# A change to a kernel

A Trainium2 kernel in Tile. Each change is traced through the code before it is run; then its result is given, and at the end why.

## The inputs

From the reference program:

~~~python
D_MODEL = 1024
BATCH = 1
SEQ = 2048
DEPTH = 2
DEC_BATCH = 8
DEC_SEQ = 8
PAST_LEN = 4096
PAGE_SIZE = 128
N_A = DEPTH // 2
N_B = DEPTH - N_A
D_RNN = D_MODEL
N_RNN_BLOCKS = 8
RNN_BLOCK = D_RNN // N_RNN_BLOCKS
CONV_W = 4
RGLRU_C = 8.0
N_HEADS = 16
HEAD_DIM = D_MODEL // N_HEADS
D_ATTN = N_HEADS * HEAD_DIM
Q_BLOCK = 128
EPS = 1e-6
kernel_name = "hawk_fox_yoco_step"
_drawn_inputs = setup_inputs
def setup_inputs(seed: int = 0) -> dict:
    key = jax.random.key(seed)
    ks = list(jax.random.split(key, 32))
    f32 = jnp.float32
    n_pages = PAST_LEN // PAGE_SIZE
    n_used = DEC_BATCH * n_pages
    n_pool = n_used + n_used // 4
    nrm = lambda k, s, sc: jax.random.normal(k, s, f32) * sc
    x_prompt = nrm(ks[0], (BATCH, SEQ, D_MODEL), 1.0)
    x_sample = nrm(ks[1], (DEC_BATCH, DEC_SEQ, D_MODEL), 1.0)
    b_f = jax.random.uniform(ks[2], (N_HEADS,), f32, 1.0, 6.0)
    cache_k = nrm(ks[3], (n_pool, PAGE_SIZE, N_HEADS, HEAD_DIM), 1.0)
    cache_v = nrm(ks[4], (n_pool, PAGE_SIZE, N_HEADS, HEAD_DIM), 1.0)
    cache_logf = jax.nn.log_sigmoid(nrm(ks[5], (n_pool, PAGE_SIZE, N_HEADS), 1.0) + b_f)
    state_rnn = nrm(ks[6], (N_A, DEC_BATCH, D_RNN), 0.5)
    state_conv = nrm(ks[7], (N_A, DEC_BATCH, CONV_W - 1, D_RNN), 1.0)
    page_table = jax.random.permutation(ks[8], n_pool)[:n_used].reshape(DEC_BATCH, n_pages).astype(jnp.int32)
    p_lam = jax.random.uniform(ks[9], (N_A, D_RNN), f32, 0.9, 0.999)
    return {
        "x_prompt": x_prompt,
        "x_sample": x_sample,
        "cache_k": cache_k,
        "cache_v": cache_v,
        "cache_logf": cache_logf,
        "state_rnn": state_rnn,
        "state_conv": state_conv,
        "page_table": page_table,
        "a_pre_norm": 1.0 + nrm(ks[10], (N_A, D_MODEL), 0.05),
        "a_post_norm": 1.0 + nrm(ks[11], (N_A, D_MODEL), 0.05),
        "a_w_in": nrm(ks[12], (N_A, D_MODEL, 2 * D_RNN), D_MODEL ** -0.5),
        "a_conv_w": nrm(ks[13], (N_A, CONV_W, D_RNN), CONV_W ** -0.5),
        "a_conv_b": nrm(ks[14], (N_A, D_RNN), 0.02),
        "a_w_ga": nrm(ks[15], (N_A, N_RNN_BLOCKS, RNN_BLOCK, RNN_BLOCK), RNN_BLOCK ** -0.5),
        "a_b_ga": nrm(ks[16], (N_A, D_RNN), 0.1),
        "a_w_gx": nrm(ks[17], (N_A, N_RNN_BLOCKS, RNN_BLOCK, RNN_BLOCK), RNN_BLOCK ** -0.5),
        "a_b_gx": nrm(ks[18], (N_A, D_RNN), 0.1),
        "a_lambda": jnp.log(p_lam) - jnp.log1p(-p_lam),
        "a_w_out": nrm(ks[19], (N_A, D_RNN, D_MODEL), D_RNN ** -0.5),
        "kv_norm": 1.0 + nrm(ks[20], (D_MODEL,), 0.05),
        "w_kv": nrm(ks[21], (D_MODEL, 2 * D_ATTN + N_HEADS), D_MODEL ** -0.5),
        "b_f": b_f,
        "b_pre_norm": 1.0 + nrm(ks[22], (N_B, D_MODEL), 0.05),
        "b_post_norm": 1.0 + nrm(ks[23], (N_B, D_MODEL), 0.05),
        "b_w_in": nrm(ks[24], (N_B, D_MODEL, 2 * D_ATTN), D_MODEL ** -0.5),
        "b_w_out": nrm(ks[25], (N_B, D_ATTN, D_MODEL), D_ATTN ** -0.5),
    }
def setup_inputs(seed=0):
    import zlib
    import numpy as np
    out = dict(_drawn_inputs(seed))
    spreads = {}
    factors = {}
    for name, (base, spread) in spreads.items():
        noise = np.random.default_rng([zlib.crc32(name.encode()), seed]).standard_normal(out[name].shape)
        drawn = base * np.exp(spread * noise) if base else spread * noise
        out[name] = __import__('jax').numpy.asarray(drawn.astype(out[name].dtype))
    for name, factor in factors.items():
        out[name] = (out[name] * factor).astype(out[name].dtype)
    return out
~~~

## The kernel

This version passes the check below. Parts that the changes do not touch are left out, as marked.

~~~python
# ... lines 1 to 4 stand in the diff
from concourse.bass import ds
from concourse.masks import make_identity
from concourse._compat import with_exitstack
F32 = mybir.dt.float32
F32R = mybir.dt.float32r
I32 = mybir.dt.int32
AF = mybir.ActivationFunctionType
ALU = mybir.AluOpType
AX = mybir.AxisListType
PSUM = bass.MemoryType.PSUM
DRAM = bass.MemoryType.DRAM
P = 128
D = 1024
KB = 8
SEQ = 2048
DB = 8
DS = 8
NSAMP = DB * DS
H = 16
HD = 64
NPG = 32
NPOOL = 320
NEG = -1.0e30
EPS = 1e-6
RSQRT_MAGIC = 1597463007.0
# ... lines 30 to 38 stand in the diff
OG = 1
NQ = 5
class Turns:
    def __init__(self, nc, pattern):
        table = {"V": nc.vector, "G": nc.gpsimd, "A": nc.scalar}
        self.engines = [table[c] for c in pattern]
        self.i = 0
    def __call__(self):
        e = self.engines[self.i % len(self.engines)]
        self.i += 1
        return e
def f(ap):
    return ap.bitcast(F32)
@with_exitstack
def tile_hawk_fox(
    ctx: ExitStack,
    tc: tile.TileContext,
    x_prompt, x_sample, cache_k, cache_v, cache_logf, state_rnn, state_conv, page_table,
    a_pre_norm, a_post_norm, a_w_in, a_conv_w, a_conv_b, a_w_ga, a_b_ga, a_w_gx, a_b_gx,
    a_lambda, a_w_out, kv_norm, w_kv, b_f, b_pre_norm, b_post_norm, b_w_in, b_w_out,
    y_p, y_s, k_p, v_p, logf_p, rnn_p, conv_p, k_s, v_s, logf_s, rnn_s, conv_s,
):
    nc = tc.nc
    V, A, G, T, S = nc.vector, nc.scalar, nc.gpsimd, nc.tensor, nc.sync
    def cp(eng, out, in_):
        if eng is A:
            A.copy(out, in_)
        elif eng is G:
# ... lines 67 to 94 left out
    def super_chunks(sizes, width):
        assert sum(sizes) == SEQ
        return [SC(i, sum(sizes[:i]), n, width) for i, n in enumerate(sizes)]
    sca, scb = super_chunks(CHUNKS_A, 384), super_chunks(CHUNKS_B, 512)
# ... lines 99 to 101 left out
    for s in sca:
        s.oh, s.ol = ({c0: dt_(f"o{x}{s.i}_{c0}", [D, C]) for c0, C in s.groups} for x in "hl")
    xh_d, xl_d = dt_("xhd", [D, CHUNKS_B[2]]), dt_("xld", [D, CHUNKS_B[2]])
    og_d = [dt_(f"ogd{qc}", [D, 512]) for qc in range(SEQ // 512)]
    x1s_d = dt_("x1s", [NSAMP, D])
    x1_d = dt_("x1", [SEQ, D])
    kth_d, ktl_d = dt_("kth", [D, SEQ]), dt_("ktl", [D, SEQ])
    qth_d, qtl_d = dt_("qth", [D, SEQ]), dt_("qtl", [D, SEQ])
    sg_d = dt_("sgd", [D, SEQ])
    v_d = dt_("vd", [SEQ, D])
    nc_d = dt_("ncd", [H, 4, SEQ])
    ks_d, vs_d = dt_("ksd", [NSAMP, D]), dt_("vsd", [NSAMP, D])
    qs_d = dt_("qsd", [2, DB, 32, 4, KB, DS])
    c_d = dt_("cd", [DB, 2, P, NPG, 8])
# ... lines 116 to 138 left out
    pt1 = ct("pt1", [1, DB * NPG], I32)
    S.dma_start(pt1[:, :], page_table.rearrange("b p -> (b p)").rearrange("(o n) -> o n", o=1))
    def sbuf(es, name, side=None):
        return es.enter_context(tc.tile_pool(name=name, bufs=1, side=side, reuse_waits="tile"))
    def banks(es, name, n):
        return es.enter_context(tc.tile_pool(name=name, bufs=n, space=PSUM, reuse_waits="tile"))
# ... lines 145 to 150 left out
    def rsqrt(ss, m, scale, post=None, w=1):
# ... lines 152 to 154 left out
        for it in range(3):
# ... lines 156 to 161 left out
            if it == 2 and post is not None:
# ... lines 163 to 180 left out
    lin = ExitStack()
    psum["dec"] = banks(ctx, "psd", 2)
    psum["mm"] = banks(lin, "mm0", 6)
    def prologue():
        with tc.tile_pool(name="pro", bufs=1, side="right") as pro:
            rows = pro.tile([43, D], F32, name="rows")
            S.dma_start(rows[0:1, :], a_pre_norm)
            S.dma_start(rows[1:5, :], a_conv_w[0])
            S.dma_start(rows[5:6, :], a_conv_b)
            S.dma_start(rows[6:7, :], a_b_ga)
            S.dma_start(rows[7:8, :], a_b_gx)
            S.dma_start(rows[8:9, :], a_lambda)
            S.dma_start(rows[9:10, :], kv_norm.rearrange("(o d) -> o d", o=1))
            S.dma_start(rows[10:11, :], b_pre_norm)
            S.dma_start(rows[11:35, :], state_conv[0].rearrange("b j d -> (b j) d"))
            S.dma_start(rows[35:43, :], state_rnn[0])
            tp = mmp()
            for k in range(KB):
                T.transpose(tp[:, k * 43:(k + 1) * 43], rows[:, k * P:(k + 1) * P], ident[:43, :43])
# ... lines 200 to 214 left out
            S.dma_start(wf[:, :, :], w_kv[:, 2 * D:2 * D + H].rearrange("(k p) m -> p k m", p=P))
# ... lines 216 to 219 left out
    def cache_sums(pro):
# ... lines 221 to 226 left out
        for b4 in range(2):
# ... lines 228 to 235 left out
            yield
# ... lines 237 to 243 left out
            yield
            for h in range(H):
                V.tensor_tensor_scan(cs[:, h, :], ones[:, :], lg[:, :, h], pre[:, h:h + 1], op0=ALU.mult, op1=ALU.add)
                if h % 4 == 3:
                    yield
            cT = pro.tile([P, 4, 2, NPG, 8], F32, name="cT", tag="cT", bufs=1)
            for g in range(4):
# ... lines 251 to 256 left out
                yield
            for b in range(4):
                for hg in range(2):
                    S.dma_start(c_d[b4 * 4 + b, hg], cT[:, b, hg])
    class Later:
        def __init__(self):
            self.t, self.q = 0, []
        def after(self, d, fn):
            self.q.append((self.t + d, fn))
# ... lines 266 to 278 left out
    def mm3(ps, lh, ll, rh, rl, nk):
        for k in range(nk):
            T.matmul(ps, lh(k), rh(k), start=(k == 0), stop=False)
            T.matmul(ps, lh(k), rl(k), start=False, stop=False)
            T.matmul(ps, ll(k), rh(k), start=False, stop=(k == nk - 1))
    stage, wkeep = ExitStack(), ExitStack()
    wpool = {"st": sbuf(stage, "stage", "right"), "ns": 2}
    wkept = sbuf(wkeep, "slots")
    wslots = [(wkept, 0), (wkept, 1), (wkept, 2), (wpool["st"], 3)]
    def wtile(k):
        pool, i = wslots.pop(0)
        wslots.append((pool, i))
# ... lines 291 to 293 left out
    class Weights:
        def __init__(self, parts, g=None):
            self.parts, self.g = parts, g
            self.st, self.t = [], []
        def fetch(self):
            kh = len(self.st)
            st = wpool["st"].tile([P, 4, 256], F32, name="wst", tag="wst", bufs=wpool["ns"])
            for col, src in self.parts:
                w = src.shape[1]
                S.dma_start(st[:, :, col:col + w], src[kh * 512:(kh + 1) * 512].rearrange("(k p) m -> p k m", p=P))
            self.st.append(st)
        def split(self):
            kh = len(self.t)
            wh, wl = wtile(4)
            st = self.st[kh]
            if self.g is None:
                cp(A, wh, st[:, :, :])
                tt(w_l(), wl, st[:, :, :], f(wh), ALU.subtract)
            else:
                for k in range(4):
                    gk = gv[:, kh * 4 + k, self.g:self.g + 1]
                    A.activation(wh[:, k, :], st[:, k, :], AF.Copy, scale=gk)
                    V.scalar_tensor_tensor(wl[:, k, :], st[:, k, :], gk, f(wh[:, k, :]), op0=ALU.mult, op1=ALU.subtract)
            self.t.append((wh, wl))
        def ready(self):
            while len(self.t) < 2:
                if len(self.st) == len(self.t):
# ... lines 321 to 327 left out
    class Feed:
        def __init__(self, todo):
            self.todo = [Weights(*a) for a in todo]
        def fetch(self):
            w = self.todo[0] if self.todo else None
            if w and len(w.st) < min(2, len(w.t) + wpool["ns"]):
                w.fetch()
        def split(self):
            w = self.todo[0] if self.todo else None
            if w and len(w.t) < len(w.st):
# ... lines 338 to 340 left out
    class Out:
        def __init__(self, src, slots):
            self.src, self.slots = src, slots
            self.raw, self.t = [], []
# ... lines 345 to 347 left out
        def fetch(self):
            j, q = divmod(len(self.raw), 4)
            if j < 2:
                raw = wpool["st"].tile([P, 2, 512], F32, name="wst", tag="wst", bufs=wpool["ns"])
                S.dma_start(raw[:, :, :], self.src[q * 256:(q + 1) * 256, j * 512:(j + 1) * 512].rearrange("(k p) m -> p k m", p=P))
                self.raw.append(raw)
        def split(self, n):
            while len(self.t) < n:
# ... lines 356 to 360 left out
                raw = self.raw[i]
                cp(A, wh, raw[:, :, :])
                tt(V, wl, raw[:, :, :], f(wh), ALU.subtract)
                self.t.append((wh, wl))
# ... lines 365 to 371 left out
    def sumsq(pool, srcs, m):
        parts = small.tile([P, 2], F32, name="sq2", tag="sq2")
        for i, src in enumerate(srcs):
            junk = pool.tile([P, 512], mybir.dt.bfloat16, name="junk", tag="junk")
            A.activation(junk[:m, :], src[:m, :], AF.Square, accum_out=parts[:m, i:i + 1])
# ... lines 377 to 386 left out
    class Norm0:
        def __init__(self, s, pool):
            self.s, self.pool = s, pool
            self.apreB = pool.tile([P, D], F32, name="apreB")
            self.xts, self.n = [], 0
            self.load(0)
            S.dma_start(self.apreB[:, :], a_pre_norm.broadcast_to([P, D]))
            for i in range(1, A0_BUFS):
                self.load(i)
        def load(self, i):
            if i < len(self.s.tiles):
                col, m, samp, tok = self.s.tiles[i]
                xt = self.pool.tile([P, D], F32, name="xt", tag="xt", bufs=A0_BUFS)
                S.dma_start(xt[:m, :], xs_flat if samp else xp_flat[tok:tok + m])
                self.xts.append(xt)
        def norm(self, n):
# ... lines 403 to 418 left out
            r = rsqrt(ss[:, :w], P, 1.0 / D, w=w)
# ... lines 420 to 423 left out
        def turned(self, xh, xl, todo):
            while todo:
# ... lines 426 to 431 left out
                yield done
    def phase_a1(s, xh, xl, a0, feed, wk, out, then, begin):
# ... lines 434 to 436 left out
        def front(n, c0, C, ups, us, up, W):
            so = sm if c0 == 0 else 0
# ... lines 439 to 445 left out
            if so:
                us8 = uc[:, :sm].rearrange("p (b q) -> p b q", b=DB)
# ... lines 448 to 451 left out
                cp(G, st_s[:, n, 0:24].rearrange("p (b j) -> p b j", b=DB), us[:, :, DS:])
            if s is sca[-1] and c0 == s.groups[-1][0]:
# ... lines 454 to 459 left out
        def gates(n, c0, C, uc, uh, ul, gh, gl):
# ... lines 461 to 469 left out
        def decay(n, c0, C, uc, tr, ti):
            a = wk.tile([P, mh], F32, name="a", tag="a", bufs=4)
            if c0 == 0:
                ws[n] = wk.tile([P, s.cols], F32, name="w", tag="w", bufs=2)
            w = ws[n][:, c0:c0 + C]
# ... lines 475 to 480 left out
        def scan(n, c0, C, a, w, ti, tg):
            so = sm if c0 == 0 else 0
            tt(G, ti[:, :C], ti[:, :C], w, ALU.mult)
            h = w
            if so:
                for b in range(DB):
# ... lines 487 to 492 left out
            if s is sca[-1] and c0 == s.groups[-1][0]:
# ... lines 494 to 499 left out
            S.dma_start(s.oh[c0][n * P:(n + 1) * P, :], f(oh[:, :C]))
            S.dma_start(s.ol[c0][n * P:(n + 1) * P, :], f(ol[:, :C]))
        pend, ready, scans = None, [], []
        def gated():
            n, c0, C, uc, uh, ul, tg, gh, gl = pend
            return (*gates(n, c0, C, uc, uh, ul, gh, gl),)
        def decayed(tr, ti):
            n, c0, C, uc, uh, ul, tg, gh, gl = pend
            a, w = decay(n, c0, C, uc, tr, ti)
            ready.append((n, c0, C, a, w, ti, tg))
            if n == KB - 1:
                A.activation(w, w, AF.Sqrt, scale=0.25)
                scans.append(ready.pop())
# ... lines 513 to 517 left out
        for n in range(KB):
            W = feed.take()
            gst = wk.tile([P, 2, P], F32, name="gst", tag="gst")
            S.dma_start(gst[:, 0, :], a_w_ga[0, n])
            S.dma_start(gst[:, 1, :], a_w_gx[0, n])
            gh = wk.tile([P, 2, P], F32R, name="gh", tag="gh", bufs=2)
# ... lines 524 to 526 left out
            for gi, (c0, C) in enumerate(s.groups):
                while covered < c0 + C:
                    covered = next(a0)
                so = sm if c0 == 0 else 0
                tn = C - so
                rh, rl = (lambda k: xh[:, k, c0:c0 + C]), (lambda k: xl[:, k, c0:c0 + C])
# ... lines 533 to 537 left out
                if so:
                    us = wk.tile([P, DB, 3 + DS], F32, name="us", tag="us")
                    cp(G, us[:, :, 0:3], gv[:, n, 11:35].rearrange("p (b j) -> p b j", b=DB))
                    A.copy(us[:, :, 3:], ups[:, :sm].rearrange("p (b q) -> p b q", b=DB))
                A.copy(up[:, 3:3 + tn], ups[:, so:C])
                uc, uh, ul = front(n, c0, C, ups, us, up, W)
# ... lines 544 to 554 left out
                pend = (n, c0, C, uc, uh, ul, tg, gh, gl)
# ... lines 556 to 561 left out
                elif gi == 0:
                    feed.fetch()
                    feed.fetch()
                else:
                    feed.split()
# ... lines 567 to 573 left out
    def states(s, pool):
        for st, cnt, done in ((st_s, 32, s.i == 0), (st_p, 4, s is sca[-1])):
            if not done:
                continue
            for j in range(2):
# ... lines 579 to 581 left out
                for k in range(4):
                    T.transpose(ps[:cnt, k * P:(k + 1) * P], st[:, j * 4 + k, :], ident[:, :])
# ... lines 584 to 590 left out
    def phase_a2(s, out, pool, put):
        lds, yps = {}, {}
        def load(i):
# ... lines 594 to 598 left out
            c0 = max(lo for lo, _ in s.groups if lo <= col)
            for t, d in ((oh, s.oh[c0]), (ol, s.ol[c0])):
                S.dma_start(f(t[:, :, :m]), d[:, col - c0:col - c0 + m].rearrange("(k p) t -> p k t", p=P))
            xt = pool.tile([P, D], F32, name="xt", tag="xt", bufs=4)
# ... lines 603 to 609 left out
        def post(i):
# ... lines 611 to 613 left out
            x1 = pool.tile([P, D], F32, name="x1", tag="x1", bufs=2)
            ss = sumsq(pool, y, m)
            r = rsqrt(ss[:m], m, 0.25 / D, post=0.5)
# ... lines 617 to 622 left out
            r2 = rsqrt(ss[:m], m, 1.0 / D)
# ... lines 624 to 634 left out
                for t, d in ((th, xh_d), (tl, xl_d)):
                    S.dma_start(d[:, dst[0]:dst[0] + m].rearrange("(k p) t -> p k t", p=P), f(t[:, :, :m]))
        apostB = None
        jobs = [(0, 0), (1, 0), (0, 1), (1, 1)] + [(i, j) for i in range(2, len(s.tiles)) for j in range(2)]
        load(0)
        load(1)
        apostB = pool.tile([P, D], F32, name="apostB")
        S.dma_start(apostB[:, :], a_post_norm.broadcast_to([P, D]))
        yield 0
        later.after(5, lambda: states(s, pool))
        for n, (i, j) in enumerate(jobs):
            if n == 1:
                out.split(8)
            product(i, j)
            later.tick()
            if j == 1:
                post(i)
# ... lines 652 to 658 stand in the diff
            pool = sbuf(es, f"b_{s.i}")
            def logf():
                zf = pool.tile([H, mx], F32, name="zf", tag="zf")
                for c0, nn in s.groups:
                    ps = tpp("z")
                    mm3(ps[:H, :nn], lambda k: wfh[:, k, :], lambda k: wfl[:, k, :],
                        lambda k: xh[:, k, c0:c0 + nn], lambda k: xl[:, k, c0:c0 + nn], KB)
                    V.tensor_copy(zf[:, c0:c0 + nn], ps[:H, :nn])
                    yield
                zps = tpp("zt")
                for i, (col, m, samp, tok) in enumerate(s.tiles):
                    T.transpose(zps[:m, i * H:(i + 1) * H], zf[:, col:col + m], ident[:H, :H])
                z = pool.tile([P, nt, H], F32, name="z", tag="z")
                e = pool.tile([P, nt, H], F32, name="ze", tag="ze")
                lf = pool.tile([P, nt, H], F32, name="lf", tag="lf")
                if sm:
                    G.memset(z[:, 0, :], 0.0)
                for i, (col, m, samp, tok) in enumerate(s.tiles):
                    tt(V, z[:m, i, :], zps[:m, i * H:(i + 1) * H], bfB[:m, :], ALU.add)
                yield
                V.scalar_tensor_tensor(e[:], z[:], -1.0, z[:], op0=ALU.mult, op1=ALU.max)
                A.activation(e[:], e[:], AF.Exp, scale=-1.0)
                yield
# ... lines 682 to 684 left out
                yield
# ... lines 686 to 690 left out
                for g0 in range(0, len(pts), 4):
# ... lines 692 to 701 left out
                    yield
                V.tensor_scalar(cf[:, :n4], cf[:, :n4], -1.0, 0.0, op0=ALU.mult, op1=ALU.add)
                for j in range(3):
                    c = pool.tile([H, mx], F32R, name="cpart", tag="zf")
                    V.tensor_copy(c[:, :n4], cf[:, :n4])
                    S.dma_start(nc_d[:, j, s.t0:s.t0 + n4], f(c[:, :n4]))
                    if j < 2:
                        tt(V, cf[:, :n4], cf[:, :n4], f(c[:, :n4]), ALU.subtract)
                    yield
                if sm:
                    sample_c(pool, lf)
            forget = logf()
            def keys(grp, cc, fb):
                w = len(grp) * P
                ps = tpp("kt")
                for j, (kf, tok) in enumerate(grp):
                    T.transpose(ps[:, j * P:(j + 1) * P], kf[:, fb * P:(fb + 1) * P], ident[:, :])
                th = pool.tile([P, 512], F32R, name="kth", tag="fth", bufs=2)
                tl = pool.tile([P, 512], F32R, name="ktl", tag="ftl", bufs=2)
                evac_pair(th[:, :w], tl[:, :w], ps[:, :w])
                r0 = cc * 256 + fb * P
# ... lines 723 to 732 stand in the diff
                    mm3(ps[:m, :256], lambda k: xh[:, k, col:col + m], lambda k: xl[:, k, col:col + m],
                        W.h(0, 256), W.l(0, 256), KB)
                    kf = pool.tile([P, 256], F32, name="kf", tag="kf", bufs=nk)
                    A.copy(kf[:m, :], ps[:m, :256])
                    sl = slice(cc * 256, (cc + 1) * 256)
                    dst = (ks_flat if samp else kp_flat[tok:tok + m]) if isk else (vs_flat if samp else vp_flat[tok:tok + m])
# ... lines 739 to 744 stand in the diff
                            for fb in range(2):
                                later.after(2 + fb, lambda grp=kfs, cc=cc, fb=fb: keys(grp, cc, fb))
                            kfs = []
                    else:
                        S.dma_start(v_d[tok:tok + m, sl], kf[:m, :])
                    later.tick()
                    if i == nt - 1 or i == 0:
                        feed.fetch()
                    if i >= 1:
# ... lines 754 to 765 stand in the diff
                            lambda k: xh[:, k, c0:c0 + nn], lambda k: xl[:, k, c0:c0 + nn], KB)
# ... lines 767 to 773 stand in the diff
                            V.scalar_tensor_tensor(tl[:, :nn], ps[:, :nn], 0.125, f(th[:, :nn]),
                                                   op0=ALU.mult, op1=ALU.subtract)
                            S.dma_start(qth_d[r * P:(r + 1) * P, pt:pt + w], f(th[:, so:nn]))
                            S.dma_start(qtl_d[r * P:(r + 1) * P, pt:pt + w], f(tl[:, so:nn]))
                            if so:
                                for hl, t in ((0, th), (1, tl)):
                                    for qd in range(4):
                                        S.dma_start(qs_d[hl, :, :, qd, r, :].rearrange("b j q -> j b q"),
                                                    f(t[qd * 32:(qd + 1) * 32, :so]).rearrange("j (b q) -> j b q", b=DB))
                        else:
                            tg = pool.tile([P, 512], F32, name="tgb", tag="tgb", bufs=2)
                            A.activation(tg[:, :nn], ps[:, :nn], AF.Tanh, scale=0.5)
                            V.scalar_tensor_tensor(tg[:, :nn], tg[:, :nn], 1.0, ps[:, :nn], op0=ALU.add, op1=ALU.mult)
                            S.dma_start(sg_d[r * P:(r + 1) * P, pt:pt + w], tg[:, so:nn])
# ... lines 788 to 798 stand in the diff
    def sample_c(pool, lf):
        lb = pool.tile([NSAMP, NSAMP], F32, name="lb")
        G.memset(lb[:, :], 1.0)
        lb3 = lb[:, :].rearrange("p (b q) -> p b q", b=DB)
        G.affine_select(lb3, lb3, pattern=[[-DS, DB], [0, DS]], compare_op=ALU.is_ge, fill=0.0, base=0,
                        channel_multiplier=1)
        G.affine_select(lb3, lb3, pattern=[[DS, DB], [1, DS]], compare_op=ALU.is_ge, fill=0.0, base=0,
                        channel_multiplier=-1)
        ps = mmp("cn")
        T.matmul(ps[:NSAMP, :H], lb[:, :], lf[:NSAMP, 0, :], start=True, stop=True)
        cn = pool.tile([NSAMP, H], F32, name="cn")
        V.tensor_copy(cn[:, :], ps[:NSAMP, :H])
        S.dma_start(cn_d[:, :], cn[:, :])
    def drain(gen):
        for _ in gen:
            pass
    def chain(*gens):
        for g in gens:
            yield from g
    class Side:
        def __init__(self, gen):
            self.gen, self.spent, self.live = gen, 0.0, True
        def upto(self, cost):
            while self.live and self.spent < cost:
                try:
# ... lines 824 to 840 stand in the diff
        G.affine_select(maskN[:, :], maskN[:, :], pattern=[[1, DS]], compare_op=ALU.is_ge, fill=NEG, base=0,
                        channel_multiplier=-1)
        amask = pool.tile([P, 4], F32, name="amask")
        G.memset(amask[:, :], 0.0)
        for q in range(4):
            G.memset(amask[q * 32:(q + 1) * 32, q:q + 1], 1.0)
        sel = pool.tile([P, 64], F32, name="sel")
        tt(V, sel[:, :], ident[:, 0:64], ident[:, 64:128], ALU.add)
        qst = pool.tile([P, 4, 4, P], F32R, name="qst")
        G.memset(f(qst[:, :, :, :]), 0.0)
        last, qbs = [], {}
        def bank(name):
            return psum["dec"].tile([P, 512], F32, name=name, tag="d", bufs=2)
        def pages(cache, rows, b, hg, g):
            with ExitStack() as order:
                if len(last) >= 2:
                    order.enter_context(tc.issue_after(last[-2]))
                regs = nc.values_load_multi_w_load_instructions(
# ... lines 859 to 872 stand in the diff
            return out
        def fetch_q(b):
            qb = [pool.tile([P, 4, KB, DS], F32R, name=f"qb{hl}", tag=f"qb{hl}", bufs=2) for hl in range(2)]
            for hl in range(2):
                for a in range(4):
                    S.dma_start(f(qb[hl][a * 32:(a + 1) * 32]), qs_d[hl, b])
            qbs[b] = qb
        def place_q(b, hg, pr):
            qb = qbs[b]
            qv = qst[:, pr].rearrange("p x (a h l q) -> p x a h l q", a=4, h=2, l=2)
            for h2 in range(2):
                for hl in range(2):
                    G.tensor_tensor(
                        qv[:, h2 * 2:h2 * 2 + 2, :, h2, hl, :],
                        f(qb[hl][:, h2 * 2:h2 * 2 + 2, hg * 4 + pr, :]).unsqueeze(2).to_broadcast([P, 2, 4, DS]),
                        amask[:, :].unsqueeze(1).unsqueeze(3).to_broadcast([P, 2, 4, DS]), op=ALU.mult)
        def fetch_c(b, hg):
            ctl = pool.tile([P, NP1, 8], F32, name="ctl", tag="ctl")
            S.dma_start(ctl[:, :NPG, :], c_d[b, hg])
# ... lines 892 to 911 stand in the diff
                    o += n
                cp(A, kth[:, :npg, :], ktr[:, :npg, :])
                tt(k_l(), ktl[:, :npg, :], ktr[:, :npg, :], f(kth[:, :npg, :]), ALU.subtract)
                return kth, ktl
            def scores(g, pr, npg, kth, ktl):
                sp = bank("dS")
                for x in range(4):
                    xs = slice(x * 32, x * 32 + 32)
                    T.matmul(sp[:, :npg * 32], qst[:, pr, x, :], kth[:, :npg, xs], start=(x == 0), stop=False)
                    T.matmul(sp[:, :npg * 32], qst[:, pr, x, :], ktl[:, :npg, xs], start=False, stop=(x == 3))
                dl.after(1, lambda: merge(g, pr, npg, sp))
            def merge(g, pr, npg, sp):
                st = pool.tile([P, 9, 32], F32, name="dst", tag="dst", bufs=2)
                V.transpose(st[:, :npg, :].rearrange("p n x -> p (n x)"), sp[:, :npg * 32])
                sv = st[:, :npg, :].rearrange("p n (h l q) -> p n h l q", h=2, l=2)
                so = sx[:, g * 8:g * 8 + npg, pr * 16:(pr + 1) * 16].rearrange("p n (h q) -> p n h q", h=2)
                tt(V, so, sv[:, :, :, 0, :], sv[:, :, :, 1, :], ALU.add)
                if pr == 3:
                    sg_ = sx[:, g * 8:g * 8 + npg, :].rearrange("p n (h q) -> p n h q", h=8)
                    tt(G, sg_, sg_, ctl[:, g * 8:g * 8 + npg, :].unsqueeze(3).to_broadcast([P, npg, 8, DS]), ALU.subtract)
                    if npg > 8:
                        sn = sx[:, NPG, :].rearrange("p (h q) -> p h q", h=8)
                        tt(G, sn, sn, maskN[:, :].unsqueeze(1).to_broadcast([P, 8, DS]), ALU.add)
                    dl.after(1, lambda: V.tensor_reduce(
                        gmx[:, g, :], sx[:, g * 8:g * 8 + npg, :].rearrange("p n x -> p x n"), axis=AX.X, op=ALU.max))
            for g in range(4):
                raws = pages(cache_k, ks_d, b, hg, g)
                npg = sum(n for _, n in raws)
                for pr in range(4):
                    kth, ktl = prep(raws, npg, pr)
                    dl.after(2, lambda g=g, pr=pr, npg=npg, kth=kth, ktl=ktl: scores(g, pr, npg, kth, ktl))
                    dl.tick()
                    yield QK
            vraws = [pages(cache_v, vs_d, b, hg, 0)]
            while dl.q:
                dl.tick()
                yield HOP
            mx = pool.tile([P, 64], F32, name="dmx", tag="dmx")
            V.tensor_reduce(mx[:, :], gmx[:, :, :].rearrange("p g x -> p x g"), axis=AX.X, op=ALU.max)
            yield HOP
# ... lines 952 to 957 left out
            yield HOP
# ... lines 959 to 961 left out
            tt(V, sx[:, :, :], sx[:, :, :], mb[:, :].unsqueeze(1).to_broadcast([P, NP1, 64]), ALU.subtract)
            yield HOP
            A.activation(sx[:, :, :], sx[:, :, :], AF.Exp)
            yield HOP
            sm_ = pool.tile([P, 64], F32, name="dsm", tag="dsm")
            V.tensor_reduce(sm_[:, :], sx[:, :, :].rearrange("p n x -> p x n"), axis=AX.X, op=ALU.add)
            yield HOP
# ... lines 969 to 973 left out
            op, sx_ = bank("dO"), sx
            def products(i, n, raw, r):
                for d in range(n):
                    for a in range(2):
                        c = ((i + d) % 2 * 2 + a) * 32
                        T.matmul(op[c:c + 32, :256], sx_[:, i + d, a * 32:(a + 1) * 32], raw[:, r + d, a * 256:(a + 1) * 256],
                                 start=(i + d < 2), stop=(i + d >= NP1 - 2))
            nxt = turns[it + 1] if it + 1 < len(turns) else None
            i = 0
            for g in range(4):
                for raw, npg in (vraws[0] if g == 0 else pages(cache_v, vs_d, b, hg, g)):
                    for r in range(0, npg, 2):
                        n = min(2, npg - r)
                        dl.after(2, lambda i=i, n=n, raw=raw, r=r: products(i, n, raw, r))
                        if i == 2:
                            total()
                        if nxt and i == 4:
                            if nxt[1] == 0:
                                fetch_q(nxt[0])
                            ctl = fetch_c(*nxt)
                        if nxt and i >= 16 and i % 4 == 0 and i < 32:
                            place_q(nxt[0], nxt[1], (i - 16) // 4)
                        i += n
                        dl.tick()
                        yield n * PV
            dl.flush()
            def result(op=op, rb=rb, b=b, hg=hg):
                ob = pool.tile([P, 256], F32, name="ob", tag="ob")
                A.copy(ob[:, :], op[:, :256])
                def pick():
                    sp = bank("dres")
                    for pr in range(4):
                        T.matmul(sp[:, pr * 16:(pr + 1) * 16], ob[:, pr % 2 * P:(pr % 2 + 1) * P], sel[:, pr * 16:(pr + 1) * 16],
                                 start=True, stop=True)
                    for h2 in range(2):
# ... lines 1009 to 1011 left out
                        tt(V, oTs[hp, hg * 4:(hg + 1) * 4, b * DS:(b + 1) * DS], pv[:, :, h2, :], rv[:, :, h2, :], ALU.mult)
# ... lines 1013 to 1015 left out
    def attention(es):
        pool = sbuf(es, "att")
# ... lines 1018 to 1023 left out
        for i in range(NQ):
            qb = pool.tile([68, 512], F32R, name=f"qbt{i}")
            G.memset(f(qb[64:68, :]), 1.0)
            qbs.append(qb)
# ... lines 1028 to 1034 left out
        for i in range(2):
            vvs.append(pool.tile([P, 16, HD], F32, name=f"vvt{i}"))
# ... lines 1037 to 1050 left out
        def load_unit(u):
            h, qc = units[u]
            assert u < done[2] + NQ
# ... lines 1054 to 1059 left out
        def top(u, j, ck):
# ... lines 1061 to 1066 left out
            ps = ps3.tile([P, 512], F32, name="sx", tag="sx", bufs=2)
# ... lines 1068 to 1075 left out
        def tops(u):
# ... lines 1077 to 1079 left out
            def row():
                ps = ps3.tile([P, 512], F32, name="mps", tag="sx", bufs=2)
# ... lines 1082 to 1087 left out
        def finish(u, ops, acc):
            h, qc = units[u]
            pr, h2 = divmod(h, 2)
# ... lines 1091 to 1099 left out
            accs.append((qc, acc))
# ... lines 1101 to 1103 left out
            if u >= len(units) - 4:
                later.after(5, lambda oT=[oTs_[qc]]: norm(pr, sums, qc, 1, oT))
            elif u % 8 == 7:
                later.after(5, lambda oT=[oTs_[c] for c in range(4)]: norm(pr, sums, 0, 4, oT))
        def total(h2, sums, todo):
            ps = ps3.tile([P, 512], F32, name="tot", tag="sx", bufs=2)
# ... lines 1110 to 1112 left out
            rows = slice(0, P) if len(todo) == 4 else slice(qc * 32, (qc + 1) * 32)
            A.copy(cs[rows, :], ps[rows, :])
# ... lines 1115 to 1117 left out
        def norm(pr, sums, q0, n, oT):
# ... lines 1119 to 1126 left out
            def gate(qc, sg):
                ps = ps3.tile([P, 512], F32, name="rp", tag="sx", bufs=2)
# ... lines 1129 to 1131 left out
                S.dma_start(og_d[qc][pr * P:(pr + 1) * P, :], sg[:, :])
            def fetch(qc):
                sg = pool.tile([P, 512], F32, name="sgt", tag="sgt", bufs=2)
                S.dma_start(sg[:, :], sg_d[pr * P:(pr + 1) * P, qc * 512:(qc + 1) * 512])
# ... lines 1136 to 1158 left out
        for _ in range(3):
            later.tick()
            yield 300
        ops = acc = None
        pair = []
        for u, (h, qc) in enumerate(units):
            for k in range(nks[u]):
# ... lines 1166 to 1169 left out
                ps = ps3.tile([P, 512], F32, name="st", tag="st", bufs=2)
# ... lines 1171 to 1181 left out
                pair.append((k, lo, p))
# ... lines 1183 to 1203 left out
                yield 4.1 * (512 - lo) * 0.42 + (done[0] - before) * 213
        later.flush()
    rows = [(NSAMP, None, x1s_d[:, :], ys_flat)]
    rows += [(P, t, x1_d[t:t + P], yp_flat[t:t + P]) for t in range(SEQ - P, -1, -P)]
    proj = {}
    def project_ready(es):
        pool = sbuf(es, "projw", "right")
        proj["g"] = pool.tile([P, D], F32, name="bpostB")
        S.dma_start(proj["g"][:, :], b_post_norm.broadcast_to([P, D]))
        out = proj["out"] = Out(b_w_out[0], 0).place(pool)
        with ExitStack() as st:
            wpool["st"], wpool["ns"] = sbuf(st, "projs", "right"), 2
            out.fetch()
            out.fetch()
            for i in range(8):
                yield 2000
                out.split(i + 1)
    def project(es):
        bpostB, out = proj["g"], proj["out"]
        pool, nb = sbuf(es, "proje", "right"), 1
        raws, lds, xs = {}, {}, {}
        def load(i):
            if i >= lim:
                return
            m, t, res, _ = rows[i]
            og = pool.tile([P, KB, P], F32, name="ogT", tag="ogT", bufs=nb)
            if t is None:
# ... lines 1231 to 1233 left out
            x1 = pool.tile([P, D], F32, name="x1", tag="x1", bufs=nb)
            S.dma_start(x1[:m, :], res)
            raws[i], xs[i] = og, x1
        def split(i):
            if i >= lim:
                return
            m = rows[i][0]
# ... lines 1241 to 1246 left out
        def post(i, yps):
            m, t, res, dst = rows[i]
            x1 = xs.pop(i)
            y = pool.tile([P, D], F32, name="yo", tag="yo", bufs=nb)
            ss = sumsq(pool, yps, m)
            r = rsqrt(ss[:m], m, 0.25 / D, post=0.5)
            for j in range(2):
                sl = slice(j * 512, (j + 1) * 512)
                V.scalar_tensor_tensor(y[:m, sl], yps[j][:m, :], r[:m, 0:1], bpostB[:m, sl], op0=ALU.mult, op1=ALU.mult)
                tt(V if i == len(rows) - 1 and j == 1 else G, y[:m, sl], y[:m, sl], x1[:m, sl], ALU.add)
                if i == len(rows) - 1:
                    S.dma_start(dst[:, sl], y[:m, sl])
            if i < len(rows) - 1:
                S.dma_start(dst, y[:m, :])
        for first, lim in ((0, EARLY), (EARLY, len(rows))):
            if first:
                yield
                pool, nb = sbuf(es, "proj"), 2
            for i in range(first, first + nb):
                load(i)
            split(first)
            load(first + nb)
            for i in range(first, lim):
                yps = []
                for j in range(2):
                    ps = mmp("y") if first else psum["dec"].tile([P, 512], F32, name="y", tag="d", bufs=2)
                    out.product(ps, rows[i][0], j, *lds[i])
                    yps.append(ps)
                    if j == 0 and nb > 1:
                        split(i + 1)
                post(i, yps)
                if nb == 1:
# ... lines 1279 to 1286 stand in the diff
            ex = ExitStack()
            xh, xl = alloc_x(sbuf(ex, f"xa_{s.i}"), s.cols)
            feed = Feed([(a_in[n],) for n in range(KB)])
            feed.fetch()
            feed.fetch()
            def turnover():
# ... lines 1293 to 1306 stand in the diff
    es0, es1, xe0, te0, pe0, wo = (ExitStack() for _ in range(6))
    a00 = Norm0(sca[0], sbuf(es0, "a0_0", "right"))
    todo = a00.norm(2)
    prologue()
    out = Out(a_w_out[0], 4)
    x0, a2 = [], []
    def turn0():
        es0.close()
        a2.append(phase_a2(sca[0], out, sbuf(te0, "a2_0", "right"), lambda g: (*x0, g)))
        out.place(sbuf(wo, "wo_0", "right"))
    recur(sca[0], a00, todo, out, turn0, lambda: next(a2[0]))
# ... lines 1318 to 1334 stand in the diff
    lim, end = scb[1].g0, scb[1].g0 + scb[1].cols
    def turn1():
        es1.close()
        a2.append(phase_a2(sca[1], out, sbuf(te1, "a2_1", "right"),
                           lambda g: (*x1, g - lim) if g < end else (g - end,)))
        out.place(sbuf(wo, "wo_1", "right"))
    recur(sca[1], a01, todo, out, turn1, lambda: next(a2[0]))
    xpool = sbuf(xe1, "xb1")
    x1.extend(alloc_x(xpool, scb[1].cols))
    drain(a2[0])
    wo.close()
    wslots[:] = [w for w in wslots if w[0] is wkept]
    gen = shared(scb[1], x1, 9)
    steps(gen, 6)
    te1.close()
# ... lines 1350 to 1360 stand in the diff
        for j in range(4):
            S.dma_start(f(t[:, :, j * P:(j + 1) * P]), d[:, j * P:(j + 1) * P].rearrange("(k p) t -> p k t", p=P))
    side.along(shared(scb[2], x2, 9), share)
    xe1.close()
    wkeep.close()
    lin.close()
    psum["att"] = banks(att, "psa", 6)
    side.along(attention(att), share)
    side.upto(1e12)
    pj = project(last)
    next(pj)
    att.close()
    psum["mm"] = banks(last, "mm2", 6)
    drain(pj)
    last.close()
_INS = ["x_prompt", "x_sample", "cache_k", "cache_v", "cache_logf", "state_rnn", "state_conv", "page_table",
        "a_pre_norm", "a_post_norm", "a_w_in", "a_conv_w", "a_conv_b", "a_w_ga", "a_b_ga", "a_w_gx", "a_b_gx",
        "a_lambda", "a_w_out", "kv_norm", "w_kv", "b_f", "b_pre_norm", "b_post_norm", "b_w_in", "b_w_out"]
_OUTS = [(1, 2048, 1024), (8, 8, 1024), (1, 2048, 16, 64), (1, 2048, 16, 64), (1, 2048, 16), (1, 1, 1024),
         (1, 1, 3, 1024), (8, 8, 16, 64), (8, 8, 16, 64), (8, 8, 16), (1, 8, 1024), (1, 8, 3, 1024)]
def build(inputs):
    import numpy as _np
    import concourse.bacc as _bacc
    import concourse.tile as _tile
    from concourse import mybir as _mybir
    nc = _bacc.Bacc("TRN2", target_bir_lowering=False, num_devices=1)
    arrays, args = {}, []
    for name in _INS:
        a = _np.ascontiguousarray(inputs[name])
        arrays[f"in_{name}_dram"] = a
        args.append(nc.dram_tensor(f"in_{name}_dram", a.shape, _mybir.dt.from_np(a.dtype), kind="ExternalInput").ap())
    for i, shape in enumerate(_OUTS):
        args.append(nc.dram_tensor(f"out_{i}_dram", shape, F32, kind="ExternalOutput").ap())
# ... lines 1394 to 1396 left out
def kernel(**inputs):
    from concourse.bass_utils import run_bass_kernel_spmd as _run
# ... lines 1399 to 1401 left out
~~~

## The check

Each version is built for the chip and then run in the instruction-level simulator with its race detector on. The run must end, and the outputs must be finite and agree with the reference within bounds. A version can fail by a data race, a semaphore race, a deadlock, NaN or inf, wrong values, a read of memory that it has not written, or a refusal by the build. The simulator fills memory that was never written with NaN and refuses most reads of bytes that still belong to an earlier tile. Tile gives a tile its slot at its first write; tiles of one tag take their slots in the order in which the code first writes them, while other ready work may be reordered; a deadlock over slots is found when the kernel is built.

## Change 1, to the kernel above

~~~diff
--- before.py
+++ after.py
@@ -1,4 +1,5 @@
 from contextlib import ExitStack
+from itertools import islice
 import concourse.bass as bass
 import concourse.tile as tile
 from concourse import mybir
@@ -30,9 +31,12 @@
 CHUNKS_A = (1024, 1024)
 A0_BUFS = 4
 CHUNKS_B = (1024, 512, 512)
+B_ORDER = [("k", 0)] + [("q", c) for c in range(4)] + [("k", 1), ("v", 0), ("v", 1), ("k", 2), ("k", 3), ("v", 2), ("v", 3)]
+B_ORDER += [("g", c) for c in range(4)]
 SHARE = 1.4
 LEAD = 12
 EARLY = 3
+FIRST = 2
 NACC = 5
 NP = 3
 ADD = "G"
@@ -652,7 +656,7 @@
                 load(i + 2)
                 later.after(3, lambda i=i: finish(i))
             yield 24 * 216
-    def phase_b(s, x, feed, nk, extra):
+    def phase_b(s, x, feed, nk):
         xh, xl = x
         sm, mx, nt = s.samp, s.cols, len(s.tiles)
         with ExitStack() as es:
@@ -723,10 +727,9 @@
                 tk = grp[0][1]
                 S.dma_start(kth_d[r0:r0 + P, tk:tk + w], f(th[:, :w]))
                 S.dma_start(ktl_d[r0:r0 + P, tk:tk + w], f(tl[:, :w]))
-            for c in range(8):
+            def token_major(kind, cc):
                 W = feed.take()
-                isk = c < 4
-                cc = c if isk else c - 4
+                isk = kind == "k"
                 kfs = []
                 for i, (col, m, samp, tok) in enumerate(s.tiles):
                     ps = mmp("kv")
@@ -739,6 +742,7 @@
                     S.dma_start(dst[:, sl], kf[:m, :])
                     if samp:
                         S.dma_start((ks_d if isk else vs_d)[:, sl], kf[:m, :])
+                        known.add((kind, cc))
                     elif isk:
                         kfs.append((kf, tok))
                         if len(kfs) == 4 or i == nt - 1:
@@ -754,12 +758,11 @@
                         feed.split()
                         feed.fetch()
                     next(forget, None)
-                    next(extra, None)
                     yield 24 * 109
-            for c in range(8):
+            def feature_major(kind, cc):
                 W = feed.take()
                 for fb in range(2):
-                    r = (c * 2 + fb) % KB
+                    r = cc * 2 + fb
                     for c0, nn in s.groups:
                         ps = mmp("qg")
                         mm3(ps[:, :nn], W.h(fb * P, (fb + 1) * P), W.l(fb * P, (fb + 1) * P),
@@ -767,7 +770,7 @@
                         so = sm if c0 == 0 else 0
                         pt = s.t0 + c0 + so - sm
                         w = nn - so
-                        if c < 4:
+                        if kind == "q":
                             th = pool.tile([P, 512], F32R, name="qth", tag="fth", bufs=2)
                             tl = pool.tile([P, 512], F32R, name="qtl", tag="ftl", bufs=2)
                             A.mul(th[:, :nn], ps[:, :nn], 0.125)
@@ -788,11 +791,14 @@
                             if so:
                                 cp(G, sgs[:, r, :], tg[:, :so])
                         later.tick()
+                        next(forget, None)
                         feed.fetch()
                         if fb == 1 or c0 > 0:
                             feed.split()
                             feed.fetch()
                         yield 24 * nn * 0.42
+            for kind, cc in B_ORDER:
+                yield from (token_major if kind in "kv" else feature_major)(kind, cc)
             later.flush()
             for _ in forget:
                 pass
@@ -824,17 +830,18 @@
                     self.spent += next(self.gen)
                 except StopIteration:
                     self.live = False
-        def along(self, gen, share):
+        def along(self, gen, share, n=None):
             start, cost = self.spent, 0.0
-            for c in gen:
+            for c in islice(gen, n):
                 cost += c
                 self.upto(start + cost * share)
     NP1 = NPG + 1
     SP = mybir.EngineType.SP
     k_l = Turns(nc, "VG")
     QK, PV, HOP = 900.0, 255.0, 300.0
-    DEC = 16 * (16 * QK + 33 * PV + 10 * HOP)
-    def decode(es):
+    TURN = 16 * QK + 33 * PV + 10 * HOP
+    known = set()
+    def decode(es, turns, nraw, nktr, nk, nsx):
         pool = sbuf(es, "dec", "right")
         maskN = pool.tile([P, DS], F32, name="maskN")
         G.memset(maskN[:, :], 0.0)
@@ -859,14 +866,15 @@
                     pt1[0:1, b * NPG + g * 8:b * NPG + g * 8 + 8], engines=[SP], min_val=0, max_val=NPOOL - 1)[1]
             out = []
             for t in range(2):
-                raw = pool.tile([P, 4, 512], F32, name="raw", tag="raw", bufs=3)
+                raw = pool.tile([P, 4, 512], F32, name="raw", tag="raw", bufs=nraw)
                 for i in range(4):
                     d = S.dma_start(raw[:, i, :], cache[ds(regs[t * 4 + i], 1), :, hg * 8:(hg + 1) * 8, :]
                                     .rearrange("o k h d -> (o k) (h d)"))
                 out.append((raw, 4))
             last.append(d.ins)
             if g == 3:
-                raw = pool.tile([P, 4, 512], F32, name="raw", tag="raw", bufs=3)
+                assert known >= {("k" if rows is ks_d else "v", hg * 2 + c) for c in range(2)}
+                raw = pool.tile([P, 4 if nraw > 2 else 1, 512], F32, name="raw", tag="raw" if nraw > 2 else "rawn", bufs=nraw if nraw > 2 else 1)
                 G.memset(raw[:, 0, :], 0.0)
                 S.dma_start(raw[:DS, 0, :], rows[b * DS:(b + 1) * DS, hg * 512:(hg + 1) * 512])
                 out.append((raw, 1))
@@ -892,20 +900,19 @@
             G.memset(ctl[:, NPG, :], 0.0)
             S.dma_start(ctl[:DS, NPG, :], cn_d[b * DS:(b + 1) * DS, hg * 8:(hg + 1) * 8])
             return ctl
-        turns = [(b, hg) for b in range(DB) for hg in range(2)]
-        fetch_q(0)
-        ctl = fetch_c(0, 0)
+        fetch_q(turns[0][0])
+        ctl = fetch_c(*turns[0])
         for pr in range(4):
-            place_q(0, 0, pr)
+            place_q(*turns[0], pr)
         dl = Later()
         for it, (b, hg) in enumerate(turns):
-            sx = pool.tile([P, NP1, 64], F32, name="sx", tag="sx", bufs=2)
+            sx = pool.tile([P, NP1, 64], F32, name="sx", tag="sx", bufs=nsx)
             gmx = pool.tile([P, 4, 64], F32, name="gmx", tag="gmx")
             def prep(raws, npg, pr):
                 cs = slice(pr * P, (pr + 1) * P)
-                ktr = pool.tile([P, 9, P], F32, name="ktr", tag="ktr", bufs=2)
-                kth = pool.tile([P, 9, P], F32R, name="dkth", tag="dkth", bufs=3)
-                ktl = pool.tile([P, 9, P], F32R, name="dktl", tag="dktl", bufs=3)
+                ktr = pool.tile([P, 9, P], F32, name="ktr", tag="ktr", bufs=nktr)
+                kth = pool.tile([P, 9, P], F32R, name="dkth", tag="dkth", bufs=nk)
+                ktl = pool.tile([P, 9, P], F32R, name="dktl", tag="dktl", bufs=nk)
                 o = 0
                 for raw, n in raws:
                     V.transpose(ktr[:, o:o + n, :], raw[:, :n, cs])
@@ -1279,8 +1286,8 @@
                     split(i + 1)
                 load(i + nb + 1)
     a_in = [[(0, a_w_in[0, :, n * P:(n + 1) * P]), (P, a_w_in[0, :, D + n * P:D + (n + 1) * P])] for n in range(KB)]
-    b_in = [([(0, w_kv[:, c * 256:(c + 1) * 256])], 9) for c in range(8)]
-    b_in += [([(0, b_w_in[0, :, c * 256:(c + 1) * 256])], 10) for c in range(8)]
+    b_cols = {"k": (w_kv, 0, 9), "v": (w_kv, D, 9), "q": (b_w_in[0], 0, 10), "g": (b_w_in[0], D, 10)}
+    b_in = [([(0, src[:, c0 + c * 256:c0 + (c + 1) * 256])], g) for kind, c in B_ORDER for src, c0, g in [b_cols[kind]]]
     def recur(s, a0, todo, out, then, begin):
         with ExitStack() as ek:
             wk = sbuf(ek, f"a1_{s.i}")
@@ -1293,14 +1300,13 @@
                 ex.close()
                 then()
             phase_a1(s, xh, xl, a0.turned(xh, xl, todo), feed, wk, out, turnover, begin)
-    def shared(s, x, nk, extra=iter(())):
+    def shared(s, x, nk):
         with ExitStack() as es:
-            if s.i > 0:
-                wpool["st"], wpool["ns"] = sbuf(es, f"wb_{s.i}"), 1
+            wpool["st"], wpool["ns"] = sbuf(es, f"wb_{s.i}"), 1
             feed = Feed(b_in)
             feed.fetch()
             feed.fetch()
-            yield from phase_b(s, x, feed, nk, extra)
+            yield from phase_b(s, x, feed, nk)
     def steps(gen, n):
         for _ in range(n):
             next(gen)
@@ -1318,17 +1324,28 @@
     x0.extend(alloc_x(sbuf(xe0, "xb0"), scb[0].cols))
     drain(a2[0])
     wo.close()
-    gen = shared(scb[0], x0, 13)
+    turns = [(b, hg) for b in range(DB) for hg in range(2)]
+    wslots[:] = [w for w in wslots if w[0] is wkept]
+    gen = shared(scb[0], x0, 9)
     steps(gen, 6)
     te0.close()
+    stage.close()
     for _ in cache_sums(sbuf(pe0, "past", "right")):
         steps(gen, 1)
     pe0.close()
-    steps(gen, 60)
+    steps(gen, 15)
+    dec = ExitStack()
+    side = Side(decode(dec, turns[:FIRST], 2, 1, 2, 1))
+    side.along(gen, FIRST * TURN / 320000, 143 - 20)
+    side.upto(1e12)
+    dec.close()
+    wst = sbuf(stage, "stage2", "right")
     a01 = Norm0(sca[1], sbuf(es1, "a0_1", "right"))
     todo = a01.norm(3)
     drain(gen)
     xe0.close()
+    wpool["st"], wpool["ns"] = wst, 2
+    wslots.append((wst, 3))
     xe1, te1, wo = ExitStack(), ExitStack(), ExitStack()
     out = Out(a_w_out[0], 4)
     x1, a2 = [], []
@@ -1350,11 +1367,11 @@
     stage.close()
     dec, att, last = ExitStack(), ExitStack(), ExitStack()
     def beside():
-        yield from decode(dec)
+        yield from decode(dec, turns[FIRST:], 3, 2, 3, 2)
         dec.close()
         yield from project_ready(last)
     side = Side(beside())
-    share = SHARE * DEC / (1024 / 128 * 24 * 4112 * 0.42 + 950000)
+    share = SHARE * (16 - FIRST) * TURN / (1024 / 128 * 24 * 4112 * 0.42 + 950000)
     side.along(gen, share)
     x2 = alloc_x(xpool, scb[2].cols)
     for t, d in zip(x2, (xh_d, xl_d)):
~~~

### Trace

1. The hunks, in order.
   - `islice` import, constants `B_ORDER` and `FIRST = 2`.
   - `phase_b` loses `extra`. Its two loops become `token_major` and `feature_major`, run in the order k0, q0-q3, k1, v0, v1, k2, k3, v2, v3, g0-g3. `known` is filled, and `next(forget, None)` is added to the feature loop.
   - `along` takes a count. `decode` takes `turns, nraw, nktr, nk, nsx`; tag `rawn` is new.
   - `b_in` is rebuilt from `b_cols`. `shared` always opens `wb_{i}`, with `ns` 1.
   - Driver: chunk 0 drops to three weight slots and nk 9, `stage` closes early, `decode` of two turns runs beside chunk 0, `stage2` opens, and the second decode takes `turns[2:]`.

2. Weights. For k c: `w_kv[:, c*256:...]`, gain 9. For v c: offset D = 1024, the old c = 4..7. For q and g: `b_w_in[0]` at 0 and D, gain 10. `r = cc * 2 + fb` gives 0..7 for both; the old `(c*2+fb) % KB` for c = 4..7 gave 0..7 too. Feed and loops both follow `B_ORDER`. Same values.

3. Does any tile of chunk 0 survive in `stage` when it closes? `wslots[:] = [w for w in wslots if w[0] is wkept]` precedes the first `next` of `gen`, so slot 3 is out before phase B takes weights. `shared` sets `wpool["st"]` to `wb_0` in its first step. `out` is drained. Right-hand stack: `stage`, `a2_0`, `wo_0`, closed from the top by `wo`, `te0`, `stage`. Clean. Three slots and one staging buffer are what chunks 1 and 2 use with the same `Feed`, and the calls of `Feed.split` keep their form.

4. Is `kf` with 9 buffers enough with 9 tiles per pass? Tile 0 is the sample; 1-4 form a group, queued at i = 4 with delays 2 and 3. The tick at i = 4 uses one, so the reads are written at i = 5 and i = 6. Tile 1's last read comes after tile 6, while its slot is next wanted by tile 10. Tiles 5-8 are read one and two ticks into the next pass, also before their slots return. Closed.

5. What has been written when the first decode reads it? Nine tiles and, at width 512 over 1088 columns, three groups give 9 yields per token pass and 6 per feature pass: 120 in all. The printed `cache_sums` yields come to 20, so `gen` stands near 6 + 20 + 15 = 41.
   - k0 ends at 9 and q0-q3 at 33, so `qs_d` is whole for `fetch_q`.
   - k1's sample tile is step 34, so `known` holds k0 and k1.
   - `logf` has roughly a dozen yields and advances each step, so `sample_c` has written `cn_d`. `c_d` comes from the finished `cache_sums`.

6. Can the assert on `known` fire? TURN = 14400 + 8415 + 3000 = 25815, share = 51630 / 320000 = 0.161. A token step of 2616 buys about 422.
   - Turn 0's V page group 3 comes near cost 23500, about 55 steps on, near step 96; v1's sample is written by about 52.
   - Turn 1 needs k2, k3 (about 61 and 70) near cost 36600, beyond step 100, then v2, v3 (about 79 and 88).
   
   No firing. `islice(gen, 123)` may exhaust `gen`; then `drain(gen)` does nothing, and the left pools close while `dec` is on the right.

7. Raw tiles with two buffers. In K, `prep` reads at once, so group g+1 takes slots whose readers are already written. In V, the products of a chunk are written one tick later. At `pages` for g = 1 the new second tile wants the slot of the old second tile, whose last product is still pending. Is that a cycle? The pending matmul reads `sx` and the old raw tile, nothing from the new one, so the scheduler may place it and release the slot. The printed base has the same shape: with 3 buffers the ninth V tile (the sample rows) waits for the sixth, whose last product is pending at that call. The new order also has no dependency back from matmul to load; `issue_after(last[-2])` only ties page loads to older page loads. No cycle.

8. `rawn` has one buffer, [P, 1, 512]; uses are `raw[:, 0, :]`, `raw[:, :1, cs]`, and `raw[:, r + d]` with 0. K's copy is read by `prep` before V's memset, and V's products are flushed before the next turn. `ktr` at 1 is read at once. `dkth`/`dktl` at 2: `scores` of p is written in the tick after prep p+1, before prep p+2. `sx` at 1: `dl.flush()` ends each turn, and `result` reads `op` and `rb`, not `sx`. All closed.

9. State across two decodes: `qst`, masks, `last`, `qbs` are rebuilt. `turns[2:]` starts at (1, 0), so `fetch_q(1)` runs first, and later batches fetch on hg = 0. `oTs` is written per `b`, `hg`, so the halves are disjoint; its allocation is not printed, but it outlives `dec` already. The last turn's deferred result relies on unprinted lines that already serve the final turn.

10. Space at the new overlap. Decode on the right: raw 16384 + rawn 2048 + ktr 4608 + kth/ktl 18432 + sx 8448 + qst 8192 + qb 4096 + dst 2304 + about 5000 = about 69.5 KB. Beside the same `gen` the base held `stage` (16384) and `a2_0`: xt 16384, x1 8192, apostB 4096, and oh/ol at 16384 if oh/ol have two buffers, about 61 KB before small tiles. `wb_0` adds 4096 and four fewer `kf` give back 4096. The full total cannot be formed, but the peak is likely a few KB above the old one. With `a0_1`, `stage2` replaces `stage` at equal size.

11. PSUM: decode has its own two `dec` banks, as it does beside chunks 1 and 2. DRAM reads of `ks_d`, `vs_d`, `qs_d` follow their writes in the code, so the tracked dependencies order them.

12. The riskiest new access is the early read of sample K/V rows, closed by `assert known >= ...` and the step counts of 5 and 6. Next come the two raw buffers, closed in 7. Remaining doubt is space and the pool name `dec` used twice. The forecast is a pass.

Verdict before the run: it passes the check (chance of passing: 82 in 100).

### Result

The version passed the check.

## Why change 1 passed

A near version deadlocked:

~~~text
DeadlockException: Deadlock detected!
Tile ctl_8352 (needed by I-8354, InstMemset from kernel.py::900) is waiting for a slot of tag 'ctl' (without tag= or offset=, a tile's tag is its name) of pool 'dec' (bufs=1); all of that tag's slots are held by ctl_6139.
Tile raw_7545 (needed by I-7546, InstMemset from kernel.py::878) is waiting for a slot of tag 'raw' (without tag= or offset=, a tile's tag is its name) of pool 'dec' (bufs=2); all of that tag's slots are held by raw_7535, raw_7540.
[cut]
~~~

From that version to this one:

~~~diff
--- before.py
+++ after.py
@@ -875,5 +875,5 @@
             if g == 3:
                 assert known >= {("k" if rows is ks_d else "v", hg * 2 + c) for c in range(2)}
-                raw = pool.tile([P, 4, 512], F32, name="raw", tag="raw", bufs=nraw)
+                raw = pool.tile([P, 4 if nraw > 2 else 1, 512], F32, name="raw", tag="raw" if nraw > 2 else "rawn", bufs=nraw if nraw > 2 else 1)
                 G.memset(raw[:, 0, :], 0.0)
                 S.dma_start(raw[:DS, 0, :], rows[b * DS:(b + 1) * DS, hg * 512:(hg + 1) * 512])
@@ -1327,5 +1327,5 @@
     turns = [(b, hg) for b in range(DB) for hg in range(2)]
     wslots[:] = [w for w in wslots if w[0] is wkept]
-    gen = shared(scb[0], x0, 10)
+    gen = shared(scb[0], x0, 9)
     steps(gen, 6)
     te0.close()
~~~

The tightest place is page group 3 of K in the first decode, `decode(dec, turns[:FIRST], 2, 1, 2, 1)`. There one `pages` call returns three tiles: two of four pages and one for the sample rows. `prep` transposes parts of all three into one `ktr`, four times, and `ktr` has one buffer.

In the near version all three share tag `raw` with two slots. The third tile's memset waits for one of the first two to be released. Their last readers are in the fourth `prep`, whose `ktr` must wait for the earlier ones, and each of those needs the third tile. That is a cycle.

The message shows it: `raw_7545` waits while `raw_7535, raw_7540` hold both slots; the five-apart numbers fit two tiles of four DMAs followed by the memset tile. `ctl_8352` waiting on `ctl_6139` likely follows, since `ctl` is read only in K's `merge`; that points to K rather than V.

This version writes `tag="raw" if nraw > 2 else "rawn"`, so the third tile has its own slot and the first `prep` can run. The kernel before the change was protected by `bufs=3`, and the second decode still is. The rule comes from the stated slot behaviour and the message. The change from 10 to 9 `kf` buffers is not in the message.

The trace in hindsight. The forecast was right. Steps 7 and 8 decided it, but only partly: step 7 tests slot turnover between groups and the V products, and step 8 tests `rawn` for reuse. Neither notes that K's group 3 needs three tiles live at once, which is what the separate tag serves. Recounted: 120 yields, about 41 steps before decode, and 64512 bytes plus about 5000 all hold. Step 10 rested on left-out allocations for `oh`/`ol`, and step 9 on unprinted lines after `pick`. The pass settles the doubts about space and about two pools named `dec` for build and simulator; a chip run is not run.

To carry over. When a tag's buffer count is cut, count the tiles that one consumer needs live together in the largest call (here K's group 3 with its extra sample tile), not only the reuse from one group to the next.
